# A change to a kernel

A Trainium2 kernel in raw Bass. Each change is traced through the code before it is run; then its result is given, and at the end why.

## The inputs

From the reference program:

~~~python
D_MODEL = 1024
BATCH = 1
SEQ = 256
DEPTH = 2
POOL_WINDOWS = (2, 4, 8, 16)
POOL_GROUP = 128
POOL_WIDTH = POOL_GROUP * len(POOL_WINDOWS)
ATTN_HEADS = 8
HEAD_DIM = 64
ATTN_WIDTH = ATTN_HEADS * HEAD_DIM
MOBA_BLOCK = 256
MOBA_TOPK = 3
Q_CHUNK = 64
RNN_BLOCKS = 10
RNN_BLOCK = 128
RNN_WIDTH = RNN_BLOCKS * RNN_BLOCK
RNN_CONV = 4
RG_C = 8.0
D_FF = 2816
FFN_CONV = 3
EPS = 1e-6
NEG_INF = -1e30
N_EVEN = (DEPTH + 1) // 2
N_ODD = DEPTH // 2
DEPTH_2 = 1
N_BRANCH = 4
D_MIX = D_MODEL // N_BRANCH
HEAD_A = 64
H_A = D_MIX // HEAD_A
LORA_W = 32
LORA_A = 32
LORA_V = 32
LORA_G = 64
LNX_EPS = 64e-5
CHUNK = 128
GROUP_B = 64
G_B = D_MIX // GROUP_B
CONV_K = 3
GROUP_D = 16
G_D = D_MIX // GROUP_D
N_STATE = 64
D_FF_2 = 4 * D_MODEL
LN_EPS = 1e-5
A_COLS = 3 * D_MIX + LORA_W + LORA_A + LORA_G
B_COLS = 2 * D_MIX
C_COLS = 3 * D_MIX
D_COLS = D_MIX
GATE_COLS = N_BRANCH * D_MODEL
OFF_B = A_COLS
OFF_C = OFF_B + B_COLS
OFF_D = OFF_C + C_COLS
OFF_G = OFF_D + D_COLS
def setup_inputs(seed=0):
    out = dict(first_inputs(seed))
    for name, value in second_inputs(seed + 1).items():
        if name != "x":
            out[name + "_2"] = value
    return out
def setup_inputs(seed=0):
    import zlib
    import numpy as np
    out = dict(_drawn_inputs(seed))
    spreads = {}
    factors = {'pa_q_gain': 5.107,
     'pa_k_gain': 5.546,
     'rg_conv_b': 2.992,
     'rg_b_a': 64.0,
     'rg_b_x': 47.717,
     'ffn_conv_b': 5.204,
     'rwkv_w2_2': 8.0,
     'rwkv_a0_2': 8.0,
     'rwkv_a2_2': 4.32,
     'rwkv_kk_2': 26.56,
     'rwkv_ka_2': 6.289,
     'rwkv_rk_2': 3.112,
     'rwkv_lnx_w_2': 8.0,
     'rwkv_lnx_b_2': 64.0,
     'sg_ln_w_2': 8.0,
     'sg_ln_b_2': 64.0,
     'sg_bs_2': 7.443,
     's5_a_re_2': 64.0,
     's5_a_im_2': 64.0,
     's5_b_re_2': 64.0,
     's5_b_im_2': 64.0,
     's5_c_re_2': 64.0,
     's5_c_im_2': 64.0,
     's5_log_dt_2': 64.0}
    for name, (base, spread) in spreads.items():
        noise = np.random.default_rng([zlib.crc32(name.encode()), seed]).standard_normal(out[name].shape)
        drawn = base * np.exp(spread * noise) if base else spread * noise
        out[name] = __import__('jax').numpy.asarray(drawn.astype(out[name].dtype))
    for name, factor in factors.items():
        out[name] = (out[name] * factor).astype(out[name].dtype)
    return out
~~~

## The kernel

This version passes the check below. Parts that the changes do not touch are left out, as marked.

~~~python
from contextlib import ExitStack
import concourse.bass as bass
import numpy as np
from concourse import mybir
F32 = mybir.dt.float32
F32R = mybir.dt.float32r
ALU = mybir.AluOpType
ACT = mybir.ActivationFunctionType
AX = mybir.AxisListType.X
MUL, ADD, SUB, MAX, MIN = ALU.mult, ALU.add, ALU.subtract, ALU.max, ALU.min
T = 256
TWO_PI = 6.283185307179586
# ... lines 13 to 21 left out
VOFF, NVEC = {}, 0
# ... lines 23 to 35 left out
def const_arrays():
# ... lines 37 to 44 left out
    hi = np.where(k <= q + 128, k - (q + 128), -1e34)
    c["dm"] = np.concatenate([lo, hi], 1)
    n = np.arange(1, 257)
    c["invc"] = np.tile(np.concatenate([1.0 / np.minimum(n, w) for w in (2, 4, 8, 16)]), (128, 1))
# ... lines 49 to 61 left out
    st = np.zeros((128, 4, 8))
# ... lines 63 to 65 left out
    return [np.concatenate([np.asarray(c[n], np.float32) for n, _ in names], 1) for names in (CONSTS, CONSTS2)]
def split8(nk):
# ... lines 68 to 86 stand in the diff
        for m in ms:
            k = 0
            for n in split8(nk):
                o.append((w, m, k, n))
                k += n
    ada = iter(range(24))
# ... lines 93 to 103 stand in the diff
        if m == 1:
# ... lines 105 to 119 left out
    for at in PLAN:
# ... lines 121 to 139 left out
NR, NS, AHEAD = 6, 5, 3
# ... lines 141 to 144 left out
        self.sem, self.n, self.at = sem, 0, {}
    def up(self, key, by=1):
        self.n += by
        self.at[key] = self.n
        return self.sem, by
    def alias(self, key):
        self.at[key] = self.n
    def wait_ge(self, e, key=None):
        if not Signal.dry:
            v, k = self.n if key is None else self.at[key], (id(e), id(self))
            if Signal.passed.get(k, 0) < v:
                Signal.passed[k] = v
                e.wait_ge(self.sem, v)
class Blank:
    def then_inc(self, *_):
        return self
# ... lines 161 to 164 left out
def build(nc, d, out):
    with ExitStack() as ctx:
        cnt = [0]
        def alloc(stack, name, shape, dt=F32):
            cnt[0] += 1
            return stack.enter_context(nc.sbuf_tensor(f"{name}_{cnt[0]}", shape, dt))
        def signal(name):
            return Signal(ctx.enter_context(nc.semaphore("s_" + name)))
        ps = [ctx.enter_context(nc.psum_tensor(f"ps{i}", [128, 512], F32)) for i in range(8)]
        cst = alloc(ctx, "cst", [128, NCONST])
        vec = alloc(ctx, "vec", [128, NVEC])
        x = alloc(ctx, "x", [128, 8, T])
        hh = alloc(ctx, "hh", [128, 8, T + 2], F32R)
        hl = alloc(ctx, "hl", [128, 8, T + 2], F32R)
# ... lines 179 to 183 left out
        rst = alloc(ctx, "rst", [128, T])
        sqa = alloc(ctx, "sqa", [128, T])
        sqt = alloc(ctx, "sqt", [128, 3, T])
        shw = alloc(ctx, "shw", [128, 3])
        dmy = alloc(ctx, "dmy", [128, 1])
        cosT = alloc(ctx, "cosT", [128, 8, T])
        sinT = alloc(ctx, "sinT", [128, 8, T])
# ... lines 191 to 194 left out
        sc32 = alloc(ctx, "sc32", [128, 8, 32])
        mrow = alloc(ctx, "mrow", [128, 512])
        st = ExitStack()
# ... lines 198 to 207 stand in the diff
        tb = alloc(st, "tb", [128, 16 + T])
# ... lines 209 to 217 stand in the diff
        hidl = [alloc(st, "hidl", [128, 22, T], F32R)] * 2
# ... lines 219 to 224 left out
        st = ExitStack()
# ... lines 226 to 235 left out
        st = ExitStack()
# ... lines 237 to 244 left out
        st = ExitStack()
# ... lines 246 to 254 left out
        N, NR_, MK = (alloc(s2, n, [128, 2, 4, 128]) for n in ("N", "NR", "MK"))
# ... lines 256 to 274 left out
        st = ExitStack()
# ... lines 276 to 287 left out
        X, Y, Q, NL = v4(bks), v4(ve), v4(kr), v4(al_)
        S0 = [ve[:, i, :].rearrange("p (j i) -> p j i", j=2) for i in range(4)]
# ... lines 290 to 295 stand in the diff
            n = dict(CONSTS)[name]
            return cst[:, COFF[name] + lo:COFF[name] + (n if hi is None else hi)]
        def P(name, i=0, n=1):
            return vec[:, VOFF[name] + i:VOFF[name] + i + n]
        def bc(name):
            return C(name).unsqueeze(1).to_broadcast([128, 4, 128])
        ones, blk, ident = C("ones"), C("blk"), C("ident")
        cpar = [s5p[:, n, :] for n in range(20)]
# ... lines 304 to 317 left out
        def tail(w, m, nk=8):
            return chunks(w, m, nk)[-1][0]
        gslot, turns, before, held = {}, 0, {}, [None] * 3
        for m, n in (at for at in PLAN if isinstance(at, tuple)):
            if n:
# ... lines 323 to 325 left out
                before[m, n] = held[i], held[j]
# ... lines 327 to 334 stand in the diff
        square, sum_v, sum_g, stat = signal("square"), signal("sum_dve"), signal("sum_pool"), signal("stat")
        mean, root, scaled, hhigh, hlow = (signal(n) for n in ("mean", "root", "scaled", "hhigh", "hlow"))
# ... lines 337 to 343 stand in the diff
        sv_act, sv_dve = signal("sconv_act"), signal("sconv_dve")
        sg_pe, sg_act, sg_dve = signal("sg_pe"), signal("sg_act"), signal("sg_dve")
        s5_pe, s5_act, s5_dve, s5_pool = signal("s5_pe"), signal("s5_act"), signal("s5_dve"), signal("s5_pool")
        rw_pe, rw_act, rw_dve = signal("rwkv_pe"), signal("rwkv_act"), signal("rwkv_dve")
        fin = signal("final")
        where = {}
# ... lines 350 to 353 left out
        def width(n):
# ... lines 355 to 360 stand in the diff
            freed = {}
            held = set()
            spin = [0]
            def mm(o, l, r, start=True, stop=True):
                return e.matmul(o, l, r, start=start, stop=stop)
            def take(key):
# ... lines 367 to 376 left out
            def give(key, s, ev):
                b = where[key]
                held.discard(b)
                freed[b] = s, ev
# ... lines 381 to 395 left out
            def project(w, ms, n):
                linear(w, ms, lambda k: (hh[:, k, 0:T], hl[:, k, 0:T]), 8, lambda k: hlow.wait_ge(e, (n, "scaled", k)))
# ... lines 398 to 415 left out
            def stats(n):
                p = take(("stat", n))
                (sum_g if n else sum_v).wait_ge(e, (n, 6))
                mm(p[:, 0:T], ones, sqa[:, :], True, False)
                square.wait_ge(e, (n, 7))
                mm(p[:, 0:T], ones, sqt[:, 2, :], False).then_inc(*stat.up(n))
                give(("stat", n), mean, n)
            def residual(n, w, nk, of, need, also=None):
                for ms in ([0, 1], [2], [3], [4], [5], [6], [7]) if nk == 8 else [[m] for m in range(8)]:
                    linear(w, ms, of, nk, need)
                    for m in ms:
                        give((w, m), resid, (n, m))
                        if also:
                            also(m)
# ... lines 430 to 448 left out
            def mod_turn():
                r, ada["late"] = ada["late"], None
                if r is not None:
                    p = take(("mod", r))
                    ada_act.wait_ge(e, r)
                    for q in range(4):
                        t = e.transpose(p[:, q * 128:q * 128 + 128], mrow[:, q * 128:q * 128 + 128], ident)
# ... lines 456 to 477 stand in the diff
                        at_act.wait_ge(e, ("v", 3))
                        for j in range(4):
# ... lines 480 to 540 stand in the diff
                early(n)
                for i, at in enumerate(EARLY[n]):
                    give(at, ff_dve, (l, "lift", i))
# ... lines 544 to 554 left out
                def also(m):
# ... lines 556 to 866 left out
        def scalar_program(e):
            split = [0]
            ada = [0]
            def act(o, i, func, scale=1.0, bias=0.0, acc=None):
                return e.activation(o, i, func, bias=bias, scale=scale, accum_out=acc)
# ... lines 872 to 881 left out
            def out_of(w, m, nk=8):
                through.wait_ge(e, tail(w, m, nk))
                return ps[where[w, m]][:, 0:T]
            def gather(n, m):
# ... lines 886 to 892 left out
                elif n:
                    stat.wait_ge(e, n - 1)
                act(sqt[:, 2 if m == 7 else m % 2, :], x[:, m, :], ACT.Square).then_inc(*square.up((n, m)))
                if m == 5 and n:
                    act(dmy[:, :], C("ones", 0, 1), ACT.Sqrt)
            def stats(n):
# ... lines 899 to 905 stand in the diff
                        ada_dve.wait_ge(e, "gsc")
                        sh = mod[:, 24 * (n - 4):24 * (n - 4) + 8].unsqueeze(2).to_broadcast([128, 8, 2])
                        act(hh[:, :, T:T + 2], sh, ACT.Copy).then_inc(*hhigh.up((n, "shift")))
                act(hh[:, m, 0:T], x[:, m, :], ACT.Copy, gain(n, m)).then_inc(*hhigh.up((n, m)))
            def h_tiles(n):
# ... lines 911 to 947 left out
            def s5_params():
# ... lines 949 to 963 left out
                for n in range(8):
# ... lines 965 to 967 left out
                    act(sinT[:, n, :], a, ACT.Sin, 6.283185).then_inc(*par_act.up(("sin", n)))
                    act(cosT[:, n, :], z, ACT.Sin, 6.283185).then_inc(*par_act.up(("cos", n)))
# ... lines 970 to 1044 stand in the diff
                        mod_step()
                residual(1, "pa_w_out", 8, also)
# ... lines 1047 to 1290 left out
            def relu_ffn():
# ... lines 1292 to 1296 left out
                for m in range(32):
# ... lines 1298 to 1302 left out
                    else:
                        if m > 3:
                            ff_dve.wait_ge(e, (2, "lo", m - 4))
                        act(r, out_of("ffn_w1", m), ACT.Relu).then_inc(*ff_act.up((2, "relu", m)))
                    ff_act.wait_ge(e, (2, "relu", m))
                    act(r, r, ACT.Square).then_inc(*ff_act.up((2, "sq", m)))
                    if m:
# ... lines 1310 to 1328 stand in the diff
            conv_ffn(1)
# ... lines 1330 to 1334 left out
        def vector_program(e):
            split = [0]
            ada = {"n": 0, "late": None}
            def tt(o, a, b, op):
                return e.tensor_tensor(o, a, b, op)
            def ts(o, a, s1, s2, op0, op1=None):
                return e.tensor_scalar(o, a, s1, None, op0) if s2 is None else e.tensor_scalar(o, a, s1, s2, op0, op1)
            def stt(o, a, s, b, op0, op1):
                return e.scalar_tensor_tensor(out=o, in0=a, scalar=s, in1=b, op0=op0, op1=op1)
            def low_of(lo, src, hi):
                return tt(lo, src, hi.bitcast(F32), SUB)
            def feed(c):
                while split[0] < min(c + AHEAD + 1, len(order)):
                    n = split[0]
                    split[0] += 1
                    if n in turn:
                        nk, j = order[n][3], turn[n] % NS
                        high.wait_ge(e, n)
                        low_of(wlo[j][:, 0:nk, :], ring[n % NR][:, 0:nk, :], whi[j][:, 0:nk, :]).then_inc(*low.up(n))
            def out_of(w, m, nk=8):
                through.wait_ge(e, tail(w, m, nk))
                return ps[where[w, m]][:, 0:T]
            def stats(n):
                stat.wait_ge(e, n)
                ts(rst[:, :], ps[where["stat", n]][:, 0:T], 1.0 / 1024, 1e-6, MUL, ADD).then_inc(*mean.up(n))
                root.wait_ge(e, n)
                e.reciprocal(rst[:, :], rst[:, :]).then_inc(*mean.up(("rst", n)))
# ... lines 1362 to 1386 left out
            def lift(o, n, i):
                w, m = EARLY[n][i]
                p = out_of(w, m)
                if n > 3:
                    e.tensor_copy(shw[:, i:i + 1], ps[where[w, m]][:, T:T + 1]).then_inc(*shifted.up((n, i)))
                return tt(o, p, rst[:, :], MUL)
# ... lines 1393 to 1414 left out
            def mod_step():
                n = ada["n"]
                ada["n"] += 1
                feed(number["ada_w", n, 1])
                if n % 8 == 7:
                    ada["late"] = n // 8
# ... lines 1421 to 1433 left out
            def s5_params():
# ... lines 1435 to 1495 left out
                for n in range(8):
# ... lines 1497 to 1508 left out
                    ts(z, a, 0.25, None, ADD).then_inc(*par_dve.up(("z", n)))
                    round_off(z, tmp).then_inc(*par_dve.up(("cos", n)))
                    yield
# ... lines 1512 to 1592 stand in the diff
                    if m == 0:
                        mod_step()
# ... lines 1595 to 2012 left out
            def relu_ffn():
# ... lines 2014 to 2017 left out
                def low_of_hid(m):
                    ff_act.wait_ge(e, (2, "hi", m))
                    low_of(hid2l[:, m, :], zz[:, m % 4, :], hid2h[:, m, :]).then_inc(*ff_dve.up((2, "lo", m)))
                for m in range(32):
                    feed(tail("ffn_w1", m))
                    if m:
# ... lines 2024 to 2042 stand in the diff
            conv_ffn(1)
            for _ in steps:
# ... lines 2045 to 2049 left out
            for k in range(8):
                stt(x[:, k, :], x[:, k, :], P("final_g", k), rst[:, :], MUL, MUL).then_inc(*fin.up(k))
        def gpsimd_program(e):
            def add_squares(n):
                for m in range(1, 7):
# ... lines 2055 to 2060 stand in the diff
                rg_act.wait_ge(e, ("i", m))
                e.tensor_tensor(ii[:, m, :], ii[:, m, :], xr[:, m, :], MUL).then_inc(*rg_pool.up(("ix", m)))
            add_squares(3)
            add_squares(4)
# ... lines 2065 to 2073 stand in the diff
                    if n - NR in turn:
                        low.wait_ge(e, n - NR)
                    else:
                        through.wait_ge(e, n - NR)
                if w == "rg_w_out":
                    src, dst = d[w][k], ring[i][:, :, :].rearrange("p a b -> p (a b)")
                elif w == "ada_w":
                    r, c = (m % 8) * 128, (m // 8) * 2048 + k * 1024
                    src, dst = d[w][r:r + 128, c:c + 1024], ring[i][:, :, :].rearrange("p a b -> p (a b)")
                else:
                    src, dst = d[w][m, :, k:k + nk, :], ring[i][:, 0:nk, :]
                e.dma_start(dst, src).then_inc(*landed[i].up(n, 16))
            for m in range(8):
# ... lines 2087 to 2095 stand in the diff
            program(Blank())
        Signal.dry, Signal.passed = False, {}
# ... lines 2098 to 2139 left out
    o["pa_w_in"] = tiles(a["pa_w_in"][0])
    o["pool_w"] = a["pa_pool_w"][0].transpose(1, 0, 2)
    o["pa_w_out"] = tiles(a["pa_w_out"][0])
    o["rg_w_in"] = tiles(a["rg_w_in"][0])
# ... lines 2144 to 2149 left out
    o["w_in"] = tiles(a["w_in_2"][0])
# ... lines 2151 to 2175 left out
~~~

## The check

Each version is built for the chip and then run in the instruction-level simulator with its race detector on. The run must end, and the outputs must be finite and agree with the reference within bounds. A version can fail by a data race, a semaphore race, a deadlock, NaN or inf, wrong values, a read of memory that it has not written, or a refusal by the build. The simulator fills memory that was never written with NaN and refuses most reads of bytes that still belong to an earlier tile.

## Change 1, to the kernel above

~~~diff
--- before.py
+++ after.py
@@ -68,19 +68,23 @@
     n = -(-nk // 8)
     return [nk // n + (i < nk % n) for i in range(n)]
 ADA_IN = ((), (2, 5, 8, 11, 14, 17, 19, 21))
-ADA_PA = (3, 4, 5, 6, 7, 8, 9)
 ADA_RG = ((5, 7, 9), (1, 3, 5, 7, 8))
 YW = ((0, 2), (2, 2), (4, 2), (6, 4))
 EARLY = [
-    [("pa_w_in", 4), ("pa_w_in", 5), ("pa_w_in", 6)],
+    [("pa_w_in", 4)],
     [("ffn_w_in0", 0), ("ffn_w_in0", 22), ("ffn_w_in0", 1)],
     [("rg_w_in", 10), ("rg_w_in", 11), ("rg_w_in", 12)],
     [("ffn_w_in1", 0), ("ffn_w_in1", 22), ("ffn_w_in1", 1)],
     [("w_in", 6), ("w_in", 2), ("w_in", 3)],
     [("ffn_w1", 0), ("ffn_w1", 1), ("ffn_w1", 2)],
 ]
-HEAD_NORMS = {8: (), 9: (), 10: (0, 1), 11: (2, 3), 12: (4,), 13: (5,), 14: (6,), 15: (7,)}
 RI = ((), (), (), (), (), (), (0, 1), (2, 3), (4, 5), (6,), (7,), (8,), (9,)) + ((),) * 7
+ATTN = [
+    4, 8, 5, 9, 6, ("N", 0), 10, ("B", 0), 7, ("S", 0), 11, ("S", 1), ("P", 0), 12, ("N", 1), ("S", 2), ("P", 1), ("T", 0),
+    13, ("B", 1), ("S", 3), ("P", 2), ("T", 1), ("A",), 14, ("S", 4), ("P", 3), ("T", 2), 15, ("S", 5), ("P", 4), ("T", 3), ("A",),
+    3, ("V",), ("S", 6), ("P", 5), ("T", 4), 2, ("O", 0), ("S", 7), ("P", 6), ("T", 5), ("A",), 1, ("O", 1), ("P", 7), ("T", 6),
+    ("A",), 0, ("T", 7), ("O", 2), ("G", 3), ("A",), ("G", 2), ("A",), ("O", 3), ("G", 1), ("A",), ("G", 0),
+]
 def weight_order():
     o = []
     def whole(w, nk, ms):
@@ -93,11 +97,10 @@
     def columns():
         n = next(ada)
         o.extend(("ada_w", n, z, 0) for z in range(2))
-    whole("pa_w_in", 8, range(4, 16))
-    for i in range(11):
-        if 1 <= i < 5:
-            whole("pa_w_in", 8, (i - 1,))
-        if i in ADA_PA:
+    for at in ATTN:
+        if isinstance(at, int):
+            whole("pa_w_in", 8, (at,))
+        elif at[0] == "A":
             columns()
     for m in range(8):
         whole("pa_w_out", 8, (m,))
@@ -198,10 +201,8 @@
         u = alloc(st, "u", [128, 4, 16 + T])
         qk = alloc(st, "qk", [128, 8, T])
         sq = alloc(st, "sq", [128, 4, T])
-        rq = alloc(st, "rq", [128, 2, T])
         vf = alloc(st, "vf", [128, 4, T])
         vt = alloc(st, "vt", [128, 2, 512])
-        pa = alloc(st, "pa", [128, 8, T])
         pah = alloc(st, "pah", [128, 8, T], F32R)
         pal = alloc(st, "pal", [128, 8, T], F32R)
         ta = alloc(st, "ta", [128, 16 + T])
@@ -209,9 +210,12 @@
         pw = alloc(st, "pw", [128, 4, 128])
         gq = alloc(st, "gq", [128, 1])
         cst2 = alloc(st, "cst2", [128, 1408])
-        L = alloc(st, "L", [128, 3, 384])
-        PT = alloc(st, "PT", [128, 3, 384])
-        sm = alloc(st, "sm", [128, 3, 8])
+        L = alloc(st, "L", [128, 8, 384])
+        PT = alloc(st, "PT", [128, 8, 384])
+        sm = alloc(st, "sm", [128, 8, 8])
+        tk = alloc(st, "tk", [128, 3, 4])
+        iv = alloc(st, "iv", [128, 2, 16])
+        ivk = alloc(st, "ivk", [128, 2, 2, 128])
         st.close()
         st = ExitStack()
         hidh = [alloc(st, "hidh", [128, 22, T], F32R)] * 2
@@ -290,6 +294,7 @@
         U0, SA, R, BT, o_ = fr, ld, aa, cs, fk
         fg, yb, yc, yd = (yin[:, 2 * n:2 * n + 2, :] for n in range(4))
         ga = cosT
+        dms = [a[:, :, :].rearrange("p a t -> p (a t)")[:, q * 384:q * 384 + 384] for a, q in [(cosT, q) for q in range(5)] + [(sinT, q) for q in range(3)]]
         lifted = {6: At[:, 0, :], 2: At[:, 1, :], 3: Rt[:, 0, :]}
         gt = [sqa[:, :], sqt[:, 2, :], rst[:, :]]
         def C(name, lo=0, hi=None):
@@ -327,8 +332,8 @@
                 held[i] = ("sum", m, n)
                 if n == 3:
                     held[j] = ("both", m)
-        xin = [signal(f"x_in{m}") for m in range(8)]
-        vecs_in, ones_in, consts_in, pool_in = (signal(n) for n in ("vecs_in", "ones_in", "consts_in", "pool_in"))
+        xin = [signal(f"x_in{m}") for m in range(2)]
+        gains_in, vecs_in, ones_in, consts_in, pool_in, poolw_in = (signal(n) for n in ("gains_in", "vecs_in", "ones_in", "consts_in", "pool_in", "poolw_in"))
         wab_in, lora_in, s5_in, sg_in, x_out = (signal(n) for n in ("wab_in", "lora_in", "s5_in", "sg_in", "x_out"))
         landed = [signal(f"landed{i}") for i in range(NR)]
         high, low, through = signal("high"), signal("low"), signal("through")
@@ -337,7 +342,7 @@
         modded, resid, plain, shifted = signal("modded"), signal("resid"), signal("plain"), signal("shifted")
         ada_pe, ada_act, ada_dve = signal("ada_pe"), signal("ada_act"), signal("ada_dve")
         par_act, par_dve = signal("s5par_act"), signal("s5par_dve")
-        at_pe, at_act, at_dve = signal("attn_pe"), signal("attn_act"), signal("attn_dve")
+        at_pe, at_act, at_dve, at_pool = signal("attn_pe"), signal("attn_act"), signal("attn_dve"), signal("attn_pool")
         ff_act, ff_dve = signal("ffn_act"), signal("ffn_dve")
         rg_pe, rg_act, rg_dve, rg_pool = signal("rg_pe"), signal("rg_act"), signal("rg_dve"), signal("rg_pool")
         mx_act, mx_dve = signal("mix_act"), signal("mix_dve")
@@ -355,6 +360,9 @@
             return T + 2 if n > 3 else T
         def first(n):
             return chunks(*EARLY[n][0], 8)[0][0]
+        def qk_tile(c):
+            j = c % 4
+            return c - 4, j // 2, 2 * (j % 2) + (c > 7)
         def pair(a, b):
             return lambda k: (a[:, k, :], b[:, k, :])
         def tensor_program(e):
@@ -456,22 +464,47 @@
                     t.then_inc(*ada_pe.up(r))
                     give(("mod", r), ada_dve, ("mod", r))
             def pool_attn():
-                def head_norm(i):
-                    p = take(("hn", i))
-                    at_act.wait_ge(e, ("sq", i))
-                    mm(p[:, 0:T], blk, sq[:, i % 4, :]).then_inc(*at_pe.up(("hn", i)))
-                    give(("hn", i), at_dve, ("hm", i))
-                    if i > 2:
-                        give(("pa_w_in", 4 + i), at_dve, ("qk", i))
-                early(0)
-                for i in range(3):
-                    give(("pa_w_in", 4 + i), at_dve, ("lift", i))
-                for ms in ([7, 8], [9], [10], [11], [12], [13], [14], [15]):
-                    project("pa_w_in", ms, 0)
-                    for i in HEAD_NORMS[ms[-1]]:
-                        head_norm(i)
-                    if ms[0] > 11:
-                        give(("pa_w_in", ms[0]), at_act, ("v", ms[0] - 12))
+                def column(c):
+                    linear("pa_w_in", [c], pair(hh[:, :, 0:T], hl[:, :, 0:T]), 8, lambda k: hlow.wait_ge(e, (0, k)))
+                    if c < 4:
+                        give(("pa_w_in", c), at_dve, ("u", c))
+                    elif c < 12:
+                        give(("pa_w_in", c), at_act, ("qk", c - 4))
+                    else:
+                        give(("pa_w_in", c), at_act, ("v", c - 12))
+                    if c == 8:
+                        row_stats()
+                def row_stats():
+                    p = take(("stat", 0))
+                    sum_v.wait_ge(e, (0, 6))
+                    square.wait_ge(e, (0, 7))
+                    mm(p[:, 0:T], ones, sqa[:, :], True, False)
+                    mm(p[:, 0:T], ones, sqt[:, 2, :], False)
+                    for z in range(2):
+                        zs = slice(z * 128, z * 128 + 128)
+                        mm(p[:, T + 2 * z:T + 2 * z + 2], sqa[:, zs], ones[:, 0:2], True, False)
+                        t = mm(p[:, T + 2 * z:T + 2 * z + 2], sqt[:, 2, zs], ones[:, 0:2], False)
+                    t.then_inc(*stat.up(0))
+                    give(("stat", 0), at_dve, "var")
+                def sums(g):
+                    p = take(("n", g))
+                    for j in range(2):
+                        for c in (4, 8):
+                            c += 2 * g + j
+                            a = qk_tile(c)[2]
+                            at_act.wait_ge(e, ("sq", c))
+                            for z in range(2):
+                                t = mm(p[:, z * 8 + 2 * a:z * 8 + 2 * a + 2], sq[:, a, z * 128:z * 128 + 128], blk[:, 0:128:64])
+                    t.then_inc(*at_pe.up(("n", g)))
+                    give(("n", g), at_dve, ("hm", g))
+                def spread(g):
+                    p = take(("b", g))
+                    at_act.wait_ge(e, ("ivk", g))
+                    for j in range(2):
+                        for z in range(2):
+                            t = mm(p[:, j * T + z * 128:j * T + z * 128 + 128], ivk[:, z, j, :], ident)
+                    t.then_inc(*at_pe.up(("b", g)))
+                    give(("b", g), at_dve, ("k", 2 * g + 1))
                 def values():
                     for z in range(2):
                         p = take(("vt", z))
@@ -480,61 +513,50 @@
                             t = e.transpose(p[:, j * 128:j * 128 + 128], vf[:, j, z * 128:z * 128 + 128], ident)
                         t.then_inc(*at_pe.up(("vt", z)))
                         give(("vt", z), at_act, ("vt", z))
-                def pool(g):
-                    project("pa_w_in", [g], 0)
-                    give(("pa_w_in", g), at_act, ("u", g))
                 def pool_out(g):
                     p = take(("po", g))
-                    at_dve.wait_ge(e, ("pool", g))
-                    pool_in.wait_ge(e, "all")
+                    at_pool.wait_ge(e, ("pool", g))
+                    poolw_in.wait_ge(e, "all")
                     mm(p[:, 0:T], pw[:, g, :], vf[:, g, :]).then_inc(*at_pe.up(("po", g)))
-                    give(("po", g), at_act, ("pa", g))
+                    give(("po", g), at_dve, ("pal", g))
                 def scores(hd):
                     j, r = hd // 2, 64 * (hd % 2)
                     p = take(("s", hd))
                     qh, kh = qk[r:r + 64, j, :], qk[r:r + 64, 4 + j, :]
-                    at_dve.wait_ge(e, ("qk", 7))
+                    at_act.wait_ge(e, ("qk", j))
+                    at_dve.wait_ge(e, ("k", j))
                     mm(p[:, 0:128], qh[:, 0:128], kh[:, 0:128])
                     mm(p[:, 128:384], qh[:, 128:256], kh).then_inc(*at_pe.up(("s", hd)))
                     give(("s", hd), at_dve, ("L", hd))
                 def turn_p(hd):
-                    z = hd % 3
                     p = take(("t", hd))
                     at_dve.wait_ge(e, ("P", hd))
                     for n in range(3):
-                        t = e.transpose(p[:, n * 128:(n + 1) * 128], L[:, z, n * 128:(n + 1) * 128], ident)
+                        t = e.transpose(p[:, n * 128:(n + 1) * 128], L[:, hd, n * 128:(n + 1) * 128], ident)
                     t.then_inc(*at_pe.up(("t", hd)))
                     give(("t", hd), at_act, ("PT", hd))
-                def values_of(hd):
-                    r, z = 64 * (hd % 2), hd % 3
-                    o = take(("o", hd))[r:r + 64, :]
+                def values_of(j):
+                    p = take(("o", j))
                     at_act.wait_ge(e, ("vt", 1))
-                    at_act.wait_ge(e, ("PT", hd))
-                    mm(o[:, 0:256], vt[:, 0, hd * 64:hd * 64 + 64], PT[:, z, 0:256], True, False)
-                    mm(o[:, 128:256], vt[:, 1, hd * 64:hd * 64 + 64], PT[:, z, 256:384], False).then_inc(*at_pe.up(("o", hd)))
-                    give(("o", hd), at_dve, ("o", hd))
-                for i in range(11):
-                    if i == 1:
-                        values()
-                    if i < 8:
-                        scores(i)
-                    if 1 <= i < 5:
-                        pool(i - 1)
-                    if 1 <= i < 9:
-                        turn_p(i - 1)
-                    if 2 <= i < 6:
-                        pool_out(i - 2)
-                    if 2 <= i < 10:
-                        values_of(i - 2)
-                    if i in ADA_PA:
-                        mod_step()
+                    for v in range(2):
+                        hd = 2 * j + v
+                        o = p[64 * v:64 * v + 64, :]
+                        at_act.wait_ge(e, ("PT", hd))
+                        mm(o[:, 0:256], vt[:, 0, hd * 64:hd * 64 + 64], PT[:, hd, 0:256], True, False)
+                        t = mm(o[:, 128:256], vt[:, 1, hd * 64:hd * 64 + 64], PT[:, hd, 256:384], False)
+                    t.then_inc(*at_pe.up(("o", j)))
+                    give(("o", j), at_dve, ("pal", 4 + j))
+                part = {"N": sums, "B": spread, "S": scores, "P": lambda hd: None, "T": turn_p, "V": values, "O": values_of, "G": pool_out, "A": mod_step}
+                for at in ATTN:
+                    if isinstance(at, int):
+                        column(at)
+                    else:
+                        part[at[0]](*at[1:])
                 def also(m):
                     mod_turn()
                     if m == 0:
                         mod_step()
-                def need(k):
-                    at_dve.wait_ge(e, ("pal", k) if k < 4 else ("al", 2 * (k - 4) + 1))
-                residual(1, "pa_w_out", 8, pair(pah, pal), need, also)
+                residual(1, "pa_w_out", 8, pair(pah, pal), lambda k: at_dve.wait_ge(e, ("pal", k)), also)
             def conv_ffn(l):
                 w = f"ffn_w_in{l}"
                 n = 2 * l + 1
@@ -899,7 +921,7 @@
                 mean.wait_ge(e, n)
                 act(rst[:, :], rst[:, :], ACT.Sqrt).then_inc(*root.up(n))
             def high_of_h(n, m):
-                last_h = {1: ("pa_w_in", 3), 2: ("ffn_w_in0", 43), 3: ("rg_w_in", 9), 4: ("ffn_w_in1", 43), 5: ("w_in", 26)}
+                last_h = {1: ("pa_w_in", 0), 2: ("ffn_w_in0", 43), 3: ("rg_w_in", 9), 4: ("ffn_w_in1", 43), 5: ("w_in", 26)}
                 if n and m == 0:
                     through.wait_ge(e, tail(*last_h[n]))
                     if n > 3:
@@ -970,75 +992,62 @@
                     yield
             steps = s5_params()
             def pool_attn():
-                e.dma_start(cst2[:, :], d["cst2"]).then_inc(*pool_in.up("invc", 16))
-                e.dma_start(pw[:, :, :], d["pool_w"]).then_inc(*pool_in.up("all", 16))
+                e.dma_start(cst2[:, :], d["cst2"]).then_inc(*pool_in.up("all", 16))
+                e.dma_start(pw[:, :, :], d["pool_w"]).then_inc(*poolw_in.up("all", 16))
                 e.dma_start(cst[:, 384:], d["cst"][:, 384:]).then_inc(*consts_in.up("all", 16))
-                def head_norm(i):
-                    r = rq[:, i % 2, :]
-                    at_dve.wait_ge(e, ("hm", i))
-                    act(r, r, ACT.Sqrt).then_inc(*at_act.up(("hr", i)))
-                def square_of(i):
-                    if i > 3:
-                        at_pe.wait_ge(e, ("hn", i - 4))
-                    if i < 3:
-                        at_dve.wait_ge(e, ("lift", i))
-                    src = qk[:, i, :] if i < 3 else out_of("pa_w_in", 4 + i)
-                    act(sq[:, i % 4, :], src, ACT.Square).then_inc(*at_act.up(("sq", i)))
-                h_tiles(0)
-                for i in range(3):
-                    square_of(i)
-                for ms in ([7, 8], [9], [10], [11], [12], [13], [14], [15]):
-                    feed(tail("pa_w_in", ms[-1]))
-                    for m in ms:
-                        if m < 12:
-                            square_of(m - 4)
-                    for i in HEAD_NORMS[ms[-1]]:
-                        head_norm(i)
-                    if ms[0] > 11:
-                        act(vf[:, ms[0] - 12, :], out_of("pa_w_in", ms[0]), ACT.Copy).then_inc(*at_act.up(("v", ms[0] - 12)))
+                def column(c):
+                    feed(tail("pa_w_in", c))
+                    if 3 < c < 12:
+                        g, a = qk_tile(c)[1:]
+                        if g:
+                            at_pe.wait_ge(e, ("n", 0))
+                        act(sq[:, a, :], out_of("pa_w_in", c), ACT.Square).then_inc(*at_act.up(("sq", c)))
+                        at_dve.wait_ge(e, "gq")
+                        act(qk[:, c - 4, :], out_of("pa_w_in", c), ACT.Copy, gq[:, :] if c < 8 else P("k_gain")).then_inc(*at_act.up(("qk", c - 4)))
+                    elif c > 11:
+                        act(vf[:, c - 12, :], out_of("pa_w_in", c), ACT.Copy).then_inc(*at_act.up(("v", c - 12)))
+                    if c == 8:
+                        stats(0)
+                        at_dve.wait_ge(e, "var")
+                        act(tk[:, 1, :], tk[:, 0, :], ACT.Sqrt).then_inc(*at_act.up("root"))
+                def sums(g):
+                    at_dve.wait_ge(e, ("hm", g))
+                    act(iv[:, g, :], iv[:, g, :], ACT.Sqrt).then_inc(*at_act.up(("hr", g)))
+                    if g == 0:
+                        act(cpar[15], P("c", 0, 8), ACT.Sigmoid).then_inc(*ada_act.up("sig"))
+                def spread(g):
+                    at_dve.wait_ge(e, ("iv", g))
+                    if g:
+                        at_pe.wait_ge(e, ("b", 0))
+                    for z in range(2):
+                        i = iv[:, g, z * 8:z * 8 + 8].rearrange("p (j s) -> p j s", j=2)[:, :, 2:4].unsqueeze(3).to_broadcast([128, 2, 2, 64])
+                        t = act(ivk[:, z, :, :].rearrange("p j (s d) -> p j s d", s=2), i, ACT.Copy)
+                    t.then_inc(*at_act.up(("ivk", g)))
                 def values():
                     for z in range(2):
+                        at_dve.wait_ge(e, "tk")
                         at_pe.wait_ge(e, ("vt", z))
-                        act(vt[:, z, :], ps[where["vt", z]][:, :], ACT.Copy).then_inc(*at_act.up(("vt", z)))
+                        act(vt[:, z, :], ps[where["vt", z]][:, :], ACT.Copy, tk[:, 1, 2 * z:2 * z + 1]).then_inc(*at_act.up(("vt", z)))
                 def scores(hd):
-                    z = hd % 3
-                    s = sm[:, z, :]
+                    s = sm[:, hd, :]
                     at_dve.wait_ge(e, ("max", hd))
-                    act(L[:, z, 0:128], L[:, z, 0:128], ACT.Exp, bias=s[:, 0:1], acc=s[:, 2:3])
-                    act(L[:, z, 128:384], L[:, z, 128:384], ACT.Exp, bias=s[:, 1:2], acc=s[:, 3:4]).then_inc(*at_act.up(("exp", hd)))
-                def pool(g):
-                    feed(tail("pa_w_in", g))
-                    act(u[:, g, 16:], out_of("pa_w_in", g), ACT.Copy).then_inc(*at_act.up(("u", g)))
+                    act(L[:, hd, 0:128], L[:, hd, 0:128], ACT.Exp, bias=s[:, 0:1], acc=s[:, 2:3])
+                    act(L[:, hd, 128:384], L[:, hd, 128:384], ACT.Exp, bias=s[:, 1:2], acc=s[:, 3:4]).then_inc(*at_act.up(("exp", hd)))
                 def turn_p(hd):
-                    z = hd % 3
                     at_pe.wait_ge(e, ("t", hd))
-                    if hd > 2:
-                        at_pe.wait_ge(e, ("o", hd - 3))
-                    act(PT[:, z, :], ps[where["t", hd]][:, 0:384], ACT.Copy).then_inc(*at_act.up(("PT", hd)))
+                    act(PT[:, hd, :], ps[where["t", hd]][:, 0:384], ACT.Copy).then_inc(*at_act.up(("PT", hd)))
                 def pool_out(g):
                     at_pe.wait_ge(e, ("po", g))
-                    act(pa[:, g, :], ps[where["po", g]][:, 0:T], ACT.Copy, P("pool_scale", g)).then_inc(*at_act.up(("pa", g)))
-                    at_act.wait_ge(e, ("pa", g))
-                    act(pah[:, g, :], pa[:, g, :], ACT.Copy).then_inc(*at_act.up(("pah", g)))
-                def values_of(hd):
-                    j, r = 4 + hd // 2, 64 * (hd % 2)
-                    at_dve.wait_ge(e, ("o", hd))
-                    act(pah[r:r + 64, j, :], pa[r:r + 64, j, :], ACT.Copy).then_inc(*at_act.up(("ah", hd)))
-                for i in range(11):
-                    if i == 1:
-                        values()
-                    if i < 8:
-                        scores(i)
-                    if 1 <= i < 5:
-                        pool(i - 1)
-                    if 1 <= i < 9:
-                        turn_p(i - 1)
-                    if 2 <= i < 6:
-                        pool_out(i - 2)
-                    if 2 <= i < 10:
-                        values_of(i - 2)
-                    if i in ADA_PA:
-                        mod_step()
+                    act(pah[:, g, :], ps[where["po", g]][:, 0:T], ACT.Copy, P("pool_scale", g)).then_inc(*at_act.up(("pah", g)))
+                def values_of(j):
+                    at_pe.wait_ge(e, ("o", j))
+                    act(pah[:, 4 + j, :], ps[where["o", j]][:, 0:T], ACT.Copy).then_inc(*at_act.up(("pah", 4 + j)))
+                part = {"N": sums, "B": spread, "S": scores, "P": lambda hd: None, "T": turn_p, "V": values, "O": values_of, "G": pool_out, "A": mod_step}
+                for at in ATTN:
+                    if isinstance(at, int):
+                        column(at)
+                    else:
+                        part[at[0]](*at[1:])
                 def also(m):
                     next(steps, None)
                     if m == 0:
@@ -1310,19 +1319,25 @@
                         high_of(m - 1)
                 high_of(31)
                 residual(6, "ffn_w2", 32)
+            e.dma_start(vec[:, 0:32], d["vec"][:, 0:32]).then_inc(*gains_in.up("all", 16))
             e.dma_start(cst[:, 0:384], d["cst"][:, 0:384]).then_inc(*ones_in.up("all", 16))
-            vecs_in.wait_ge(e, "all")
+            e.dma_start(vec[:, 32:], d["vec"][:, 32:]).then_inc(*vecs_in.up("all", 16))
+            at_dve.wait_ge(e, "dummy")
+            act(dmy[:, :], dmy[:, :], ACT.Sqrt).then_inc(*at_act.up("dummy"))
+            gains_in.wait_ge(e, "all")
             for m in range(8):
-                xin[m].wait_ge(e, m)
+                xin[m // 4].wait_ge(e, m // 4)
                 high_of_h(0, m)
-            feed(-4)
+                if m == 3:
+                    feed(-4)
+            feed(-3)
             for m in range(4):
                 gather(0, m)
             feed(-2)
             for m in range(4, 8):
                 gather(0, m)
             feed(first(0))
-            act(cpar[15], P("c", 0, 8), ACT.Sigmoid).then_inc(*ada_act.up("sig"))
+            vecs_in.wait_ge(e, "all")
             pool_attn()
             conv_ffn(0)
             rglru()
@@ -1512,81 +1527,74 @@
                 par_act.wait_ge(e, ("cos", 7))
             steps = s5_params()
             def pool_attn():
-                e.memset(u[:, :, 0:16], 0.0)
-                e.memset(ta[:, 0:16], 0.0)
-                e.memset(tb[:, 0:16], 0.0).then_inc(*at_dve.up("zeros"))
                 ts(gq[:, :], P("q_gain"), 0.125, None, MUL).then_inc(*at_dve.up("gq"))
-                def head_norm(i):
-                    r = rq[:, i % 2, :]
-                    at_pe.wait_ge(e, ("hn", i))
-                    if i > 1:
-                        at_dve.wait_ge(e, ("qk", i - 2))
-                    ts(r, ps[where["hn", i]][:, 0:T], 1.0 / 64, 1e-6, MUL, ADD).then_inc(*at_dve.up(("hm", i)))
-                    at_act.wait_ge(e, ("hr", i))
-                    e.reciprocal(r, r).then_inc(*at_dve.up(("hi", i)))
+                def column(c):
+                    feed(tail("pa_w_in", c))
+                    if c < 4:
+                        mean.wait_ge(e, ("rst", 0))
+                        tt(u[:, c, 16:], out_of("pa_w_in", c), rst[:, :], MUL).then_inc(*at_dve.up(("u", c)))
+                    if c == 8:
+                        row_stats()
+                def row_stats():
+                    p = ps[where["stat", 0]]
+                    stat.wait_ge(e, 0)
+                    ts(rst[:, :], p[:, 0:T], 1.0 / 1024, 1e-6, MUL, ADD).then_inc(*mean.up(0))
+                    ts(tk[:, 0, :], p[:, T:T + 4], 1.0 / 1024, 1e-6, MUL, ADD).then_inc(*at_dve.up("var"))
                     at_dve.wait_ge(e)
-                    p = qk[:, i, :] if i < 3 else out_of("pa_w_in", 4 + i)
-                    stt(qk[:, i, :], p, gq[:, :] if i < 4 else P("k_gain"), r, MUL, MUL).then_inc(*at_dve.up(("qk", i)))
-                h_tiles(0)
-                for i in range(3):
-                    lift(qk[:, i, :], 0, i).then_inc(*at_dve.up(("lift", i)))
-                for ms in ([7, 8], [9], [10], [11], [12], [13], [14], [15]):
-                    feed(tail("pa_w_in", ms[-1]))
-                    for i in HEAD_NORMS[ms[-1]]:
-                        head_norm(i)
-                def pool(g):
-                    feed(tail("pa_w_in", g))
-                    cur = u[:, g, :]
-                    at_act.wait_ge(e, ("u", g))
-                    for w in range(g + 1):
-                        s = 1 << w
-                        nxt = (ta, tb)[w % 2]
-                        at_dve.wait_ge(e)
-                        tt(nxt[:, 16:], cur[:, 16:], cur[:, 16 - s:16 + T - s], ADD).then_inc(*at_dve.up(("sum", g, w)))
-                        cur = nxt
-                    pool_in.wait_ge(e, "all")
+                    ts(tk[:, 2, :], tk[:, 0, :], 1e-6, None, MUL).then_inc(*at_dve.up("eps"))
+                    root.wait_ge(e, 0)
+                    e.reciprocal(rst[:, :], rst[:, :]).then_inc(*mean.up(("rst", 0)))
+                    at_act.wait_ge(e, "root")
+                    e.reciprocal(tk[:, 1, :], tk[:, 1, :]).then_inc(*at_dve.up("tk"))
+                def sums(g):
+                    at_pe.wait_ge(e, ("n", g))
+                    at_dve.wait_ge(e, "eps")
+                    for z in range(2):
+                        t = ts(iv[:, g, z * 8:z * 8 + 8], ps[where["n", g]][:, z * 8:z * 8 + 8], 1.0 / 64, tk[:, 2, 2 * z:2 * z + 1], MUL, ADD)
+                    t.then_inc(*at_dve.up(("hm", g)))
+                    at_act.wait_ge(e, ("hr", g))
+                    e.reciprocal(iv[:, g, :], iv[:, g, :]).then_inc(*at_dve.up(("iv", g)))
+                    if g == 0:
+                        ada_act.wait_ge(e, "sig")
+                        tt(cpar[15], cpar[15], P("c", 0, 8), MUL).then_inc(*ada_dve.up("silu"))
+                        ada_dve.wait_ge(e)
+                        e.tensor_copy(sc32[:, :, :], cpar[15].unsqueeze(2).to_broadcast([128, 8, 32])).then_inc(*ada_dve.up("sc32"))
+                def spread(g):
+                    at_pe.wait_ge(e, ("b", g))
+                    for v in range(2):
+                        j = 2 * g + v
+                        at_act.wait_ge(e, ("qk", 4 + j))
+                        tt(qk[:, 4 + j, :], ps[where["b", g]][:, v * T:v * T + T], qk[:, 4 + j, :], MUL).then_inc(*at_dve.up(("k", j)))
+                def scores(hd):
+                    s, p = sm[:, hd, :], ps[where["s", hd]]
+                    g, a = hd // 4, 4 * (hd // 2 % 2) + hd % 2
+                    at_pool.wait_ge(e, ("dm", hd))
+                    at_dve.wait_ge(e, ("iv", g))
+                    at_pe.wait_ge(e, ("s", hd))
+                    stt(L[:, hd, 0:128], p[:, 0:128], iv[:, g, a:a + 1], dms[hd][:, 0:128], MUL, ADD)
+                    stt(L[:, hd, 128:384], p[:, 128:384], iv[:, g, 8 + a:9 + a], dms[hd][:, 128:384], MUL, ADD).then_inc(*at_dve.up(("L", hd)))
                     at_dve.wait_ge(e)
-                    tt(cur[:, 16:], cur[:, 16:], cst2[:, 384 + g * T:384 + (g + 1) * T], MUL).then_inc(*at_dve.up(("mean", g)))
-                    at_dve.wait_ge(e)
-                    at_act.wait_ge(e, ("vt", 1))
-                    tt(vf[:, g, :], cur[:, 16:], u[:, g, 16:], SUB).then_inc(*at_dve.up(("pool", g)))
-                def scores(hd):
-                    z = hd % 3
-                    s = sm[:, z, :]
-                    slope = 2.0 ** (-8.0 * (hd + 1) / 8)
-                    at_pe.wait_ge(e, ("s", hd))
-                    pool_in.wait_ge(e, "all")
-                    if hd > 2:
-                        at_pe.wait_ge(e, ("t", hd - 3))
-                    stt(L[:, z, :], cst2[:, 0:384], slope, ps[where["s", hd]][:, 0:384], MUL, ADD).then_inc(*at_dve.up(("L", hd)))
-                    at_dve.wait_ge(e)
-                    e.tensor_reduce(s[:, 0:1], L[:, z, 0:128], AX, MAX, negate=True)
-                    e.tensor_reduce(s[:, 1:2], L[:, z, 128:384], AX, MAX, negate=True).then_inc(*at_dve.up(("max", hd)))
+                    e.tensor_reduce(s[:, 0:1], L[:, hd, 0:128], AX, MAX, negate=True)
+                    e.tensor_reduce(s[:, 1:2], L[:, hd, 128:384], AX, MAX, negate=True).then_inc(*at_dve.up(("max", hd)))
+                def softmax(hd):
+                    s = sm[:, hd, :]
                     at_act.wait_ge(e, ("exp", hd))
                     e.reciprocal(s[:, 4:6], s[:, 2:4]).then_inc(*at_dve.up(("inv", hd)))
                     at_dve.wait_ge(e)
-                    ts(L[:, z, 0:128], L[:, z, 0:128], s[:, 4:5], None, MUL)
-                    ts(L[:, z, 128:384], L[:, z, 128:384], s[:, 5:6], None, MUL).then_inc(*at_dve.up(("P", hd)))
+                    ts(L[:, hd, 0:128], L[:, hd, 0:128], s[:, 4:5], None, MUL)
+                    ts(L[:, hd, 128:384], L[:, hd, 128:384], s[:, 5:6], None, MUL).then_inc(*at_dve.up(("P", hd)))
                 def pool_out(g):
                     at_act.wait_ge(e, ("pah", g))
-                    low_of(pal[:, g, :], pa[:, g, :], pah[:, g, :]).then_inc(*at_dve.up(("pal", g)))
-                def values_of(hd):
-                    j, r = 4 + hd // 2, 64 * (hd % 2)
-                    at_pe.wait_ge(e, ("o", hd))
-                    e.tensor_copy(pa[r:r + 64, j, :], ps[where["o", hd]][r:r + 64, 0:256]).then_inc(*at_dve.up(("o", hd)))
-                    at_act.wait_ge(e, ("ah", hd))
-                    low_of(pal[r:r + 64, j, :], pa[r:r + 64, j, :], pah[r:r + 64, j, :]).then_inc(*at_dve.up(("al", hd)))
-                for i in range(11):
-                    if i < 8:
-                        scores(i)
-                    if 1 <= i < 5:
-                        pool(i - 1)
-                    if 2 <= i < 6:
-                        pool_out(i - 2)
-                    if 2 <= i < 10:
-                        values_of(i - 2)
-                    if i in ADA_PA:
-                        mod_step()
+                    stt(pal[:, g, :], ps[where["po", g]][:, 0:T], P("pool_scale", g), pah[:, g, :].bitcast(F32), MUL, SUB).then_inc(*at_dve.up(("pal", g)))
+                def values_of(j):
+                    at_act.wait_ge(e, ("pah", 4 + j))
+                    low_of(pal[:, 4 + j, :], ps[where["o", j]][:, 0:T], pah[:, 4 + j, :]).then_inc(*at_dve.up(("pal", 4 + j)))
+                part = {"N": sums, "B": spread, "S": scores, "P": softmax, "T": lambda hd: None, "V": lambda: None, "O": values_of, "G": pool_out, "A": mod_step}
+                for at in ATTN:
+                    if isinstance(at, int):
+                        column(at)
+                    else:
+                        part[at[0]](*at[1:])
                 def also(m):
                     next(steps, None)
                     mod_turn()
@@ -2024,19 +2032,19 @@
                         low_of_hid(m - 1)
                 low_of_hid(31)
                 residual(6, "ffn_w2", 32)
-            vecs_in.wait_ge(e, "all")
+            e.memset(dmy[:, :], 1.0).then_inc(*at_dve.up("dummy"))
+            gains_in.wait_ge(e, "all")
             for m in range(8):
                 low_of_h(0, m)
-            feed(-3)
+                if m == 3:
+                    feed(-3)
+            feed(-2)
             for m in range(1, 7):
                 add_squares(0, m)
                 if m == 2:
                     feed(-1)
             feed(first(0))
-            ada_act.wait_ge(e, "sig")
-            tt(cpar[15], cpar[15], P("c", 0, 8), MUL).then_inc(*ada_dve.up("silu"))
-            ada_dve.wait_ge(e)
-            e.tensor_copy(sc32[:, :, :], cpar[15].unsqueeze(2).to_broadcast([128, 8, 32])).then_inc(*ada_dve.up("sc32"))
+            vecs_in.wait_ge(e, "all")
             pool_attn()
             conv_ffn(0)
             rglru()
@@ -2055,6 +2063,28 @@
                     square.wait_ge(e, (n, m))
                     sum_g.wait_ge(e)
                     e.tensor_tensor(sqa[:, :], sqa[:, :], sqt[:, m % 2, :], ADD).then_inc(*sum_g.up((n, m)))
+            def pooled(g):
+                cur = u[:, g, :]
+                at_dve.wait_ge(e, ("u", g))
+                for w in range(g + 1):
+                    s = 1 << w
+                    nxt = (ta, tb)[w % 2]
+                    at_pool.wait_ge(e)
+                    e.tensor_tensor(nxt[:, 16:], cur[:, 16:], cur[:, 16 - s:16 + T - s], ADD).then_inc(*at_pool.up(("sum", g, w)))
+                    cur = nxt
+                at_pool.wait_ge(e)
+                e.tensor_tensor(cur[:, 16:], cur[:, 16:], cst2[:, 384 + g * T:384 + (g + 1) * T], MUL).then_inc(*at_pool.up(("mean", g)))
+                at_pool.wait_ge(e)
+                at_pe.wait_ge(e, ("vt", 1))
+                e.tensor_tensor(vf[:, g, :], cur[:, 16:], u[:, g, 16:], SUB).then_inc(*at_pool.up(("pool", g)))
+            e.memset(u[:, :, 0:16], 0.0)
+            e.memset(ta[:, 0:16], 0.0)
+            e.memset(tb[:, 0:16], 0.0).then_inc(*at_pool.up("zeros"))
+            pool_in.wait_ge(e, "all")
+            for hd in range(8):
+                e.tensor_scalar(dms[hd], cst2[:, 0:384], 2.0 ** -(hd + 1), None, MUL).then_inc(*at_pool.up(("dm", hd)))
+            for g in (3, 2, 1, 0):
+                pooled(g)
             add_squares(1)
             add_squares(2)
             for m in range(10):
@@ -2065,9 +2095,8 @@
             add_squares(5)
             add_squares(6)
         def sync_program(e):
-            e.dma_start(vec[:, :], d["vec"]).then_inc(*vecs_in.up("all", 16))
-            for m in range(8):
-                e.dma_start(x[:, m, :], d["xT"][:, m, :]).then_inc(*xin[m].up(m, 16))
+            for m in range(2):
+                e.dma_start(x[:, 4 * m:4 * m + 4, :], d["xT"][:, 4 * m:4 * m + 4, :]).then_inc(*xin[m].up(m, 16))
             for n, (w, m, k, nk) in enumerate(order):
                 i = n % NR
                 if n >= NR:
@@ -2087,9 +2116,9 @@
                 fin.wait_ge(e, m)
                 e.dma_start(out[:, m, :], x[:, m, :]).then_inc(*x_out.up("all", 16))
             x_out.wait_ge(e, "all")
-        signals = (*xin, *landed, vecs_in, ones_in, consts_in, pool_in, wab_in, lora_in, s5_in, sg_in, x_out, high, low, through,
+        signals = (*xin, *landed, vecs_in, ones_in, consts_in, pool_in, poolw_in, wab_in, lora_in, s5_in, sg_in, x_out, high, low, through,
                    square, sum_v, sum_g, stat, mean, root, scaled, hhigh, hlow, modded, resid, plain, shifted, ada_pe, ada_act, ada_dve,
-                   par_act, par_dve, at_pe, at_act, at_dve, ff_act, ff_dve, rg_pe, rg_act, rg_dve, rg_pool, mx_act, mx_dve,
+                   par_act, par_dve, at_pe, at_act, at_dve, at_pool, gains_in, ff_act, ff_dve, rg_pe, rg_act, rg_dve, rg_pool, mx_act, mx_dve,
                    sv_act, sv_dve, sg_pe, sg_act, sg_dve, s5_pe, s5_act, s5_dve, s5_pool, rw_pe, rw_act, rw_dve, fin)
         Signal.dry = True
         for program in (tensor_program, vector_program, scalar_program, gpsimd_program, sync_program):
~~~

### Trace

1. The hunks, in order.
   - `EARLY[0]` shrinks to one tile. `ATTN` replaces `ADA_PA` and `HEAD_NORMS` and drives `weight_order`.
   - Buffers: `rq` and `pa` go; `L`, `PT`, `sm` get 8 slots; `tk`, `iv`, `ivk` are new; `dms` aliases `cosT`/`sinT`.
   - Signals: two `xin`; new `gains_in`, `poolw_in`, `at_pool`. Helper `qk_tile`.
   - TensorE: `column`, `row_stats`, `sums`, `spread`, per-pair `values_of`.
   - ScalarE: `last_h[1]` becomes column 0; matching stages; split `vec` DMA; dummy Sqrt; feeds moved.
   - VectorE: matching stages; sigmoid/silu moved into `sums(0)`.
   - GpSimd: pooling and `dms`. Sync: two x DMAs. The signal list grows.

2. `ATTN` counts. Columns run 4,8,5,9,6,10,7,11,12,13,14,15,3,2,1,0: all 16, column 0 last, so `last_h` names the right chunk. `("A",)` follows T1, T3, T5, T6, G3, G2 and G1: seven, as `ADA_PA` had. The eighth `mod_step` stays in `also(0)`. `weight_order` and the three programs that consume it iterate the same list.

3. Algebra of the unscaled projection. `hh` holds x·gain, without the row factor r. Q normalised is q/sqrt(mean(q²)+1e-6/r²), and 1/r² is `tk[:,0]`. `ts(tk[:, 2, :], tk[:, 0, :], 1e-6...)` followed by `1.0 / 64, tk[:, 2, 2*z:2*z+1], MUL, ADD` gives that. V gets `tk[:, 1, 2*z:2*z+1]`, after `at_dve.wait_ge(e, "tk")`; `u` gets `rst`. Values agree.

4. Index check of `iv`. c=4 gives (0,0,0), c=8 (4,0,1), c=5 (1,0,2), c=9 (5,0,3); c=6 starts g=1. Column in `iv` is `z*8+2*a+s`. Head 3 reads a=`4*1+1`=5: q of the second pair, second head, correct. Head 7 has g=1 and the same 5. K heads are `[:, :, 2:4]` of each group of four, matching a=1 and a=3. The product with `ident` gives `ivk` transposed, at `j*T+z*128`, ending at 512: one full bank.

5. Does one start flag erase another sum in `row_stats`? The group at 0:T is finished before the z=0 pair starts, and z=0 before z=1. The Trainium skill's PSUM page says `first_mm` clears bits and not data, so finished sums remain. In `sums` every matmul is complete alone. In `values_of`, the two heads use partitions 0:64 and 64:128, different quadrants; within each, 0:256 starts and 128:256 accumulates. Closed.

6. Buffer reuse. `sq` has four slots: columns with g=1 wait `at_pe ("n", 0)`. TensorE does column 6 before N0, and N0 needs only squares 4,8,5,9, so ScalarE stalling inside column 6 makes no cycle. `ivk`: `spread(1)` waits `("b", 0)`. `L`, `PT`, `sm` have one slot per head, so the removed waits on `("t", hd-3)` and `("o", hd-3)` have nothing to protect. `vf`: GpSimd waits `("vt", 1)` before overwriting. `ta`/`tb`: `at_pool.wait_ge(e)` precedes every stage, including the first of the next g.

7. Zeros of `u`, `ta`, `tb` are written by GpSimd before `zeros`; DVE writes only `u[:, c, 16:]`, and the pool waits `("u", g)`. `dms` is written after `pool_in`, and `scores` waits `("dm", hd)`. Largest slice of `cosT` ends at 5·384=1920 of 2048. Later sin/cos writes: the DVE steps follow `at_dve.wait_ge(e)` in scores, and the printed `par_dve` rounding precedes ScalarE's Sin; the exact ScalarE waits are left out.

8. Signal order for `tk`, `iv`. ScalarE waits `"var"`; DVE waits `"root"` before the reciprocal. `iv`: `("hm")`, Sqrt, `("hr")`, reciprocal, `("iv")`; `scores` and ScalarE's `spread` wait `("iv", g)`. `qk`: `("k", j)` follows `("qk", 4+j)`, and TensorE waits both operands. First score S0 follows B0; S4 follows B1.

9. Start-up feeds: does DVE's `feed(-2)` before `add_squares` deadlock against ScalarE's `gather`? DVE's formula `c + AHEAD + 1` gives chunk counts 1, 2, 3 for -3, -2, -1. ScalarE's feed is left out. If it had the same formula, the earlier kernel (`feed(-4)` before gathers, DVE `feed(-3)` before sums) would give no chunk to the one DVE awaits, and the gathers, which must reuse `sqt`, would lock. That kernel ends, so the ScalarE feed leads by one: -4 gives 1, -3 gives 2, -2 gives 3. Now ScalarE provides 2 before the gathers, matching DVE's 2; the third is awaited after `add_squares(0, 2)` and given after `gather(0, 3)`, as before. Closed.

10. PSUM readers. Column banks of q, k and v are read by ScalarE alone; u by DVE; s, n, b and stat by DVE. For `po` and `o`, ScalarE reads first and DVE waits `("pah", …)`; the release is `("pal", …)`, the last read. `give(("stat", 0), at_dve, "var")` follows the `rst` read on DVE's queue, which the Trainium skill's PSUM page calls strict FIFO. `stt` and `tt` take at most one PSUM tensor each; GpSimd touches only SBUF.

11. Loads. `dmy` is memset before `"dummy"`. `xin[m // 4]` covers both halves. `gains_in` covers vec 0:32 for `gain(0, m)`; the offset table is left out. `vecs_in` is awaited before `pool_attn` on both readers. `poolw_in` guards `pw`. `ident`, `blk` and `ones` ride on `ones_in`, whose TensorE wait is not among the printed lines; the removed `early(0)` might have held it, which cannot be decided here. Likewise `hlow` key `(0, k)` comes from the left-out `low_of_h`.

12. Space: +7680+7680+160+48+128+2048 −2048−8192 = +7504 bytes in the first phase, about 78132 bytes in all. Phases share one region, and the other phases are left out, so the total cannot be formed. Before the next phase overlays it, TensorE's G0 waits for `("pool", 0)`, GpSimd's last access.

13. Weighing: no printed line yields a race, cycle or wrong value. The riskiest new access is `dms` in `cosT`/`sinT`, written by GpSimd and closed by `at_pool.wait_ge(e, ("dm", hd))`. Remaining risk lies in the unseen `ones_in` wait, the gain offsets and space. The forecast is a pass.

Verdict before the run: it passes the check (chance of passing: 75 in 100).

### Result

The version passed the check. It also gave the right result on a Trainium2 chip.

## Why change 1 passed

A near version failed with a data race:

~~~text
RaceCondition: Single-core race (core 0)
READ(tk_51) without proper synchronization with prior op WRITE(tk_51) which is DVE instruction #23, but this READ is only synchronized with DVE instructions through #22.
Prior Instruction I-3114 : DVE TensorScalarPtr out=[dt.float32@tk_51_set:[[12, 128], [1, 4]]] in=[dt.float32@ps2_set+256:[[512, 128], [1, 4]], 0.0009765625, 0.000001] op0=AluOpType.mult reverse0=False op1=AluOpType.add reverse1=False apply_transpose=False is_tensor_scalar_addr=False is_scalar_tensor_tensor=False is_tensor_tensor_scan=False negate_second_output=False  update:S[s_attn_dve]++1
[cut]
~~~

From that version to this one (the hunks that bear on the fault; 5 others are left out):

~~~diff
--- before.py
+++ after.py
@@ -1009,4 +1009,5 @@
                     if c == 8:
                         stats(0)
+                        at_dve.wait_ge(e, "var")
                         act(tk[:, 1, :], tk[:, 0, :], ACT.Sqrt).then_inc(*at_act.up("root"))
                 def sums(g):
~~~

The weakest place is `tk`, the row variance beside `rst`. In `row_stats` VectorE issues `ts(rst[:, :], …).then_inc(*mean.up(0))` and then `ts(tk[:, 0, :], p[:, T:T + 4], …).then_inc(*at_dve.up("var"))`. ScalarE's `stats(0)` waits `mean.wait_ge(e, n)`, which covers only the first write. The next ScalarE line reads `tk[:, 0, :]`, so `at_dve.wait_ge(e, "var")` before it carries the order.

The near version lacks that wait. Its message names the write of `tk_51` from `ps2_set+256` (+256 is T), DVE #23, and says the read is synchronized through #22. That fits `mean.up(0)` on #22. The printed part of the message does not name the reader. The added wait stands directly before ScalarE's `act(tk[:, 1, :], tk[:, 0, :], ACT.Sqrt)`, and the only other printed read of `tk[:, 0, :]`, VectorE's own for `eps`, follows `at_dve.wait_ge(e)`.

The rule comes from the message and the code: a wait covers a write only up to the increment it counts. The rest of the chain is closed: `"root"` before the reciprocal, `"tk"` before the value copy, `"eps"` before `iv`.

The trace in hindsight. Step 8 decided it: "ScalarE waits `"var"`; DVE waits `"root"` before the reciprocal", of which the near version lacked the first wait. Step 13 ranked `dms` as the riskiest access; that one is closed by `("dm", hd)`.



Recounted, growth is 17744 − 10240 = 7504 bytes and the phase total is 78132. The seven `("A",)` entries also stand.

Steps 7, 9, 11 and 12 rested on left-out lines: ScalarE's waits before the Sin, ScalarE's `feed` formula (inferred), the `ones_in` wait and gain offsets, and the other phases' space. The pass in the simulator and the right result on the chip show that none of these stopped this version.

To carry over. When one block of an engine writes two results with separate increments, as `rst` and `tk` here, check that each reader on another engine waits for the increment of the result that it reads or for a later one of that block, and not only for the earlier one.
